# A change to a kernel

A Trainium2 kernel in raw Bass. Each change is traced through the code before it is run; then its result is given, and at the end why.

## The inputs

From the reference program:

~~~python
D_MODEL = 2048
BATCH = 1
SEQ = 256
DEPTH = 1
MIX_WIDTH = D_MODEL
ATTN_WIDTH = MIX_WIDTH // 2
LRU_WIDTH = MIX_WIDTH - ATTN_WIDTH
HEAD_DIM = 64
N_Q_HEADS = ATTN_WIDTH // HEAD_DIM
N_KV_HEADS = 4
Q_PER_KV = N_Q_HEADS // N_KV_HEADS
WINDOW = 128
BLOCK = 128
ROPE_THETA = 10000.0
LRU_BLOCK = 64
N_LRU_BLOCKS = LRU_WIDTH // LRU_BLOCK
CONV_WIDTH = 4
CONV_PAD_LEFT = 2
CONV_PAD_RIGHT = CONV_WIDTH - 1 - CONV_PAD_LEFT
LRU_C = 8.0
PEER_HEADS = 8
PEER_QDIM = 256
PEER_HALF = PEER_QDIM // 2
N_KEYS = 128
N_EXPERTS = N_KEYS * N_KEYS
PEER_TOPK = 16
PEER_CHUNK = 128
EPS = 1e-6
NEG = -1e30
Q_COLS = N_Q_HEADS * HEAD_DIM
KV_COLS = N_KV_HEADS * HEAD_DIM
IN_COLS = Q_COLS + 2 * KV_COLS + 2 * LRU_WIDTH
DEPTH_2 = 2
N_A_LAYERS = DEPTH_2 // 2
N_B_LAYERS = DEPTH_2 - N_A_LAYERS
SSD_EXPAND = 2
SSD_D_INNER = SSD_EXPAND * D_MODEL
SSD_HEAD_DIM = 64
SSD_N_HEADS = SSD_D_INNER // SSD_HEAD_DIM
SSD_N_GROUPS = 8
SSD_HEADS_PER_GROUP = SSD_N_HEADS // SSD_N_GROUPS
def setup_inputs(seed=0):
    out = dict(first_inputs(seed))
    for name, value in second_inputs(seed + 1).items():
        if name != "x":
            out[name + "_2"] = value
    return out
def setup_inputs(seed=0):
    import zlib
    import numpy as np
    out = dict(_drawn_inputs(seed))
    spreads = {}
    factors = {'sink': 8.0,
     'fwd_ba': 8.0,
     'fwd_bx': 8.0,
     'bwd_ba': 8.0,
     'bwd_bx': 8.0,
     'g_attn_out': 4.927,
     'g_lru_out': 5.356,
     'g_ffn': 8.0,
     'ada_b_2': 6.647,
     'ln_g_2': 3.938,
     'ln_b_2': 4.016,
     'a_conv_b_2': 8.0,
     'a_D_2': 8.0,
     'a_norm_g_2': 8.0}
    for name, (base, spread) in spreads.items():
        noise = np.random.default_rng([zlib.crc32(name.encode()), seed]).standard_normal(out[name].shape)
        drawn = base * np.exp(spread * noise) if base else spread * noise
        out[name] = __import__('jax').numpy.asarray(drawn.astype(out[name].dtype))
    for name, factor in factors.items():
        out[name] = (out[name] * factor).astype(out[name].dtype)
    return out
~~~

## The kernel

This version passes the check below. Parts that the changes do not touch are left out, as marked.

~~~python
from contextlib import ExitStack
import numpy as np
import concourse.bass as bass
from concourse import mybir
ALU = mybir.AluOpType
ACT = mybir.ActivationFunctionType
AX = mybir.AxisListType
F32 = mybir.dt.float32
F32R = mybir.dt.float32r
BF16 = mybir.dt.bfloat16
U32 = mybir.dt.uint32
ds = bass.ds
P = 128
S = 256
# ... lines 15 to 31 left out
ADA = 512
DI = 4096
SG, SN, SHEADS = 8, 128, 64
XC = DI // P
BC = XC + 2 * SG
# ... lines 37 to 64 left out
STREAM = [
# ... lines 66 to 68 left out
    ("xbc", 24), ("z", 16), ("a_out", 16), ("k2", 12), ("v2", 12), ("z2", 4), ("q2", 12), ("b_out", 4),
# ... lines 70 to 76 left out
ADA_STAGES = [("up1", 2), ("down0", 3), ("up2", 2), ("down1", 3), ("up3", 2), ("down3", 3),
              ("z", 3), ("a_out", 3), ("kv2", 3)]
ADA_SEGMENT = {"down0": 2, "down1": 4, "down3": 6, "z": 7, "a_out": 1, "kv2": 3}
# ... lines 80 to 88 left out
class Chain:
    def __init__(self, eng, sem):
        self.eng, self.sem, self.n = eng, sem, 0
# ... lines 92 to 98 left out
    def wait(self, back=0):
        n = self.n - back
        self.eng.wait_ge(self.sem, n if self.offset is None else self.offset + n)
# ... lines 102 to 104 left out
    def loop_from(self, j, first, per):
        self.start, self.per = self.n, per
        self.offset = j * per - first * per
# ... lines 108 to 111 left out
def build(nc, a, out):
    ctx = ExitStack()
    with ctx:
# ... lines 115 to 119 left out
        def sem(name):
            if name not in names:
                names[name] = ctx.enter_context(nc.semaphore(name))
            return names[name]
        PS = psum("PS", [P, 8, 512])
# ... lines 125 to 150 left out
        stat = sb("stat", [P, 16])
# ... lines 152 to 214 left out
        acc_up = sb("acc_up", [P, 2, ADA], F32, experts)
        acc_down = sb("acc_down", [P, 3, ADA], F32, experts)
        st2_hi = sb("st2_hi", [P, 2, S], F32R, experts)
        st2_lo = sb("st2_lo", [P, 2, S], F32R, experts)
        gate_sum = sb("gate_sum", [P, 2, EB, 8], F32, experts)
        experts.close()
        final = ExitStack()
        row = sb("row", [P, D], F32, final)
        final.close()
        peer.close()
        ssd = ExitStack()
        for_a = ExitStack()
        a_lo = sb("a_lo", [P, XC, S], F32R, for_a)
        a_gate = sb("a_gate", [P, D], F32, for_a)
        a_product = sb("a_product", [P, TT, TILE], F32, for_a)
        for_a.close()
        for_a = ExitStack()
        a_space = sb("a_space", [P, XC, S], F32, for_a)
        a_rows = sb("a_rows", [P, 2, D], F32, for_a)
        for_a.close()
        xbc = sb("xbc", [P, BC, S], F32, ssd)
        spreading = ExitStack()
        gate_space = sb("gate_space", [P, 2, D], F32, spreading)
        ada_a = sb("ada_a", [P, 3, ADA], F32, spreading)
        ada_acc_a = sb("ada_acc_a", [P, 3, ADA], F32, spreading)
        a_bn = sb("a_bn", [P, TT, 4, 6], F32, spreading)
        a_moments = sb("a_moments", [P, TT, 2], F32, spreading)
        gate_t = sb("gate_t", [KC, 2, P], F32, spreading)
# ... lines 243 to 248 stand in the diff
        causal = sb("causal", [P, 384], F32, ssd)
        dts = sb("dts", [SHEADS, 2, S], F32, ssd)
        zt = sb("zt", [P, 2, S], F32, ssd)
        dtn = sb("dtn", [P, TT, SHEADS], F32, ssd)
        acn = sb("acn", [P, TT, SHEADS], F32, ssd)
        for_dt = ExitStack()
        w_dt = sb("w_dt", [P, KC, SHEADS], F32, for_dt)
        for_dt.close()
        sq = sb("sq", [P, 4, S], F32, ssd)
        for_dt = ExitStack()
        w_dt_hi = sb("w_dt_hi", [P, KC, SHEADS], F32R, for_dt)
        w_dt_lo = sb("w_dt_lo", [P, KC, SHEADS], F32R, for_dt)
        for_dt.close()
        cbm = sb("cbm", [P, 2, 384], F32, ssd)
        ex = sb("ex", [P, 4, 384], F32, ssd)
        ada_z = sb("ada_z", [P, 3, ADA], F32, ssd)
        ada_acc_z = sb("ada_acc_z", [P, 3, ADA], F32, ssd)
        rg = sb("rg", [P, SG * S], F32, ssd)
        decay_rows = sb("decay_rows", [P, 4, S], F32, ssd)
        decay_kept = nc.dram_tensor("decay_kept", (SHEADS, S), F32).ap()
        ssd.close()
        dil = ExitStack()
        k2T = sb("k2T", [P, DG * DH, S], F32, dil)
        v2n = sb("v2n", [P, TT, DG * DH * P], F32, dil)
        xt2_hi = sb("xt2_hi", [P, KC, S], F32R, dil)
        xt2_lo = sb("xt2_lo", [P, KC, S], F32R, dil)
        cd = sb("cd", [P, CD.n], F32, dil)
        sm2 = sb("sm2", [P, 2, 8], F32, dil)
# ... lines 277 to 302 left out
        CHUNKS = {"down0": 0, "down1": 64, "down2": 128, "down3": 192, "a_out": 256}
# ... lines 304 to 315 left out
        def st(first, second, s):
            return (first if s < 2 else second)[:, s % 2, :]
# ... lines 318 to 342 left out
        def _(sp):
# ... lines 344 to 347 left out
            def weight(name, j, u, half=0):
                first = name == STREAM[0][0] and type(j) is int
                if not first:
                    sp.wait_ge(lo_done, 4 * (j + FIRST_BODY[name]) + u - 3)
                sp.dma_start(raw[:, u, :], tile_source(name, j, u, half)).then_inc(raw_loaded[u], 16)
            for name, n in STREAM:
                if name[:-1] == "down":
                    for half in range(2):
                        with sp.Fori(8 * half, 8 * half + 8) as j:
# ... lines 357 to 359 left out
                if name == "xbc":
                    with sp.Fori(0, 10) as j:
# ... lines 362 to 364 left out
                    sp.dma_start(decay_kept, dts[:, 1, :]).then_inc(sem("decay_stored"), 16)
                    with sp.Fori(10, n) as j:
# ... lines 367 to 374 left out
                with sp.Fori(start, n) as j:
# ... lines 376 to 384 left out
        def _(pool):
# ... lines 386 to 398 left out
            def lows(name, start=0, end=None):
                if start == 0:
                    pool.wait_ge(lo_done, 4 * (FIRST_BODY[name] + 1))
                with pool.Fori(start, end or NB[name]) as j:
# ... lines 403 to 415 left out
            def ada_tiles(stage, k, buffer):
                for q in range(3):
                    ada_tile(stage, ADA_SEGMENT[stage], k, q, q, buffer)
            for quarter in range(1, QUARTERS):
                with pool.Fori(0, 16) as k:
                    for slot, segment in enumerate((0, 5)):
                        ada_tile(f"up{quarter}", segment, k, quarter - 1, slot, ada)
                down = f"down{quarter - 1 if quarter < 3 else 3}"
                with pool.Fori(0, 16) as k:
                    ada_tiles(down, k, ada)
            pool.wait_ge(sem("peer_added"), 2 * QUARTERS)
            pool.dma_start(row[:, :], a["rows"][0].partition_broadcast(P)).then_inc(sem("rows_loaded"), 16)
            pool.dma_start(w_dt[:, :, :], a["w_dt"]).then_inc(sem("w_dt_loaded"), 16)
            pool.dma_start(causal[:, :], a["causal"]).then_inc(sem("w_dt_loaded"), 16)
            lows("xbc", 0, 14)
            pool.wait_ge(sem("decay_stored"), 16)
            for n in range(4):
                load_row(n)
            lows("xbc", 14)
            pool.wait_ge(sem("mod_done"), 6)
            ada_tiles("z", 0, ada_z)
            for n in range(4, SHEADS + 6):
                if n < SHEADS:
                    pool.wait_ge(sem("decays_read"), n - 3)
                    load_row(n)
                if n >= 6 and (n - 6) % 4 < 3 and (n - 6) // 4 < 15:
                    q = (n - 6) % 4
                    ada_tile("z", ADA_SEGMENT["z"], (n - 6) // 4 + 1, q, q, ada_z)
            pool.wait_ge(sem("sums_out"), SG)
# ... lines 445 to 453 stand in the diff
                pool.dma_start(a_rows[:, r, :], a["rows"][1 + r].partition_broadcast(P)).then_inc(sem("rows_loaded"), 16)
            pool.dma_start(cd[:, :], a["cd"]).then_inc(sem("distances_loaded"), 16)
            with pool.Fori(0, 16) as k:
                ada_tiles("kv2", k, ada_k)
            pool.wait_ge(tile_used, 4 * FIRST_BODY["b_out"])
            pool.dma_start(gate_row[:, :], gates_kept[1].partition_broadcast(P)).then_inc(sem("gate_loaded"), 16)
            pool.wait_ge(sem("head_product"), DH)
            for r in range(2):
                pool.dma_start(last_rows[:, r, :], a["rows"][3 + r].partition_broadcast(P))\
                    .then_inc(sem("rows_loaded"), 16)
        @block.tensor
        def _(pe):
            def three(o, w_h, w_l, x_h, x_l, start, stop):
                pe.matmul(o, w_h, x_h, start=start, stop=False, skip_group_check=True)
                pe.matmul(o, w_h, x_l, start=False, stop=False, skip_group_check=True)
                return pe.matmul(o, w_l, x_h, start=False, stop=stop, skip_group_check=True)
            def block_product(name, j, b, o, source=(xt_hi, xt_lo)):
                for h in range(2):
                    u = 2 * b + h
                    pe.wait_ge(lo_done, 4 * j + (4 * FIRST_BODY[name] + u + 1))
                    for k in range(8):
                        w = slice(k * P, k * P + P)
                        last = three(o, w_hi[:, u, w], w_lo[:, u, w],
                                     source[0][:, 8 * h + k, :], source[1][:, 8 * h + k, :],
                                     h == 0 and k == 0, h == 1 and k == 7)
                    last.then_inc(tile_used, 1)
            def channel_blocks(name, free, before):
                with pe.Fori(0, NB[name]) as j:
# ... lines 482 to 484 left out
            def turned_blocks(name, free, before, n, between=()):
# ... lines 486 to 497 left out
                for end, work in between:
                    if end > start:
                        with pe.Fori(start, end) as j:
# ... lines 501 to 505 left out
                with pe.Fori(start, NB[name]) as j:
# ... lines 507 to 509 left out
            def step_product():
                pe.wait_ge(sem("w_dt_split"), 2)
                for k in range(KC):
                    last = three(PS[0:SHEADS, 2, 0:S], w_dt_hi[:, k, :], w_dt_lo[:, k, :], xt_hi[:, k, :], xt_lo[:, k, :],
# ... lines 514 to 703 left out
            with pe.Fori(1, 12) as j:
# ... lines 705 to 712 left out
            with pe.Fori(12, 16) as j:
# ... lines 714 to 732 left out
            def up_stage(quarter, n_before):
# ... lines 734 to 747 left out
                with pe.Fori(1, 16) as j:
# ... lines 749 to 765 left out
            def down_stage(quarter, n_before, spreading, sums):
# ... lines 767 to 791 left out
                with pe.Fori(1, 7) as j:
# ... lines 793 to 804 left out
                with pe.Fori(9, 15) as j:
# ... lines 806 to 827 left out
            def turn_steps():
                pe.wait_ge(sem("decay_done"), 1)
                for tt in range(TT):
                    t = slice(tt * P, tt * P + P)
                    pe.transpose(PS[:, 3, tt * 64:tt * 64 + 64], dts[:, 0, t], ident[0:SHEADS, 0:SHEADS])
                    last = pe.transpose(PS[:, 3, P + tt * 64:P + tt * 64 + 64], dts[:, 1, t], ident[0:SHEADS, 0:SHEADS])
# ... lines 834 to 843 left out
            def cb_group(g):
# ... lines 845 to 847 left out
                pe.matmul(PS[:, bank, 0:S], xbc[:, g + XC, 0:P], xbc[:, g + XC + SG, :],
                          start=True, stop=True, skip_group_check=True)
                pe.matmul(PS[:, bank, S:S + P], xbc[:, g + XC, P:S], xbc[:, g + XC + SG, P:S],
                          start=True, stop=True, skip_group_check=True).then_inc(sem("cb_product"), 1)
            def group_sum(g, bank=2):
                pe.wait_ge(sem("chunks_summed"), g + 1)
                if g:
                    pe.wait_ge(sem("sums_out"), g)
                pe.matmul(PS[:, bank, 0:S], ones, sq[:, 0, :], start=True, stop=True, skip_group_check=True)\
                    .then_inc(sem("group_summed"), 1)
            def first_group():
                pe.wait_ge(sem("conv_read"), 2 + XC + SG + 1)
# ... lines 860 to 868 left out
                    pe.wait_ge(sem("xd_done"), 2 * g + 2)
                if b >= 2:
                    pe.wait_ge(sem("y_added"), b - 1)
                heads = [(slice(64 * r, 64 * r + 64), (2 * b + r) % 8 * 64, (2 * b + r) % 4) for r in range(2)]
                for rows, k, m in heads:
                    pe.matmul(PS[rows, 5 + b % 2, 0:S], xd[:, g % 2, 0, k:k + 64], ex[:, m, 0:S], start=True, stop=False,
                              skip_group_check=True)
                for rows, k, m in heads:
                    pe.matmul(PS[rows, 5 + b % 2, P:S], xd[:, g % 2, 1, k:k + 64], ex[:, m, S:S + P],
                              start=False, stop=True, skip_group_check=True).then_inc(sem("y_product"), 1)
            for n in range(SHEADS):
                g, k = divmod(n, 8)
                h, b = n % 2, n // 2
                if h == 0 and b >= 2:
                    pe.wait_ge(sem("z_taken"), b - 1)
                pe.wait_ge(lo_done, 4 * FIRST_BODY["z"] + n + 1)
                for kk in range(8):
                    w = slice(kk * P, kk * P + P)
                    last = three(PS[:, z_bank[b % 2], 0:S], w_hi[:, n % 4, w], w_lo[:, n % 4, w],
                                 xt_hi[:, 8 * h + kk, :], xt_lo[:, 8 * h + kk, :],
                                 h == 0 and kk == 0, h == 1 and kk == 7)
                last.then_inc(tile_used, 1)
                if h:
                    y_pair(b)
                if n == 0:
                    pe.wait_ge(sem("ssd_ready"), 1)
                    pe.wait_ge(dve_free, 2 + DVE_BLOCKS["xbc"] + BC)
                if k == 0 and g + 1 < SG:
# ... lines 897 to 903 stand in the diff
                if i < XC:
                    pieces = [(i, g * 512, 2 * tt + g, tt) for tt in range(TT) for g in range(2)]
                else:
                    part, pair = divmod(i - XC, XC // 2)
                    pieces = [(2 * pair + k, k * 512, 4 + 2 * part + tt, tt) for k in range(2) for tt in rows]
                pe.wait_ge(stage_lo_done, CHUNKS["a_out"] + pieces[-1][0] + 1)
                for chunk, c, bank, tt in pieces:
                    y_h, y_l = (st_hi, st_lo) if chunk < 2 else (a_hi, a_lo)
                    t, o = slice(tt * P, tt * P + P), PS[:, bank, :]
                    pe.matmul(o, y_h[:, chunk, t], w_hi[:, i % 4, c:c + 512], start=chunk == 0, stop=False,
                              skip_group_check=True)
                    pe.matmul(o, y_l[:, chunk, t], w_hi[:, i % 4, c:c + 512], start=False, stop=False,
                              skip_group_check=True)
                    last = pe.matmul(o, y_h[:, chunk, t], w_lo[:, i % 4, c:c + 512], start=False, stop=chunk == XC - 1,
                                     skip_group_check=True)
                return last
            def turn_gates():
                pe.wait_ge(sem("mod_done"), 9)
                for n in range(2):
                    last = pe.transpose(PS[0:KC, 7, n * P:n * P + P], mod[:, 48 * n + 32:48 * n + 48], ident)
                last.then_inc(sem("gates_turned"), 1)
            pe.wait_ge(sem("cb_done"), SG)
            pe.wait_ge(sem("xd_done"), 2 * SG)
            pe.wait_ge(sem("sums_out"), SG - 1)
            for i in range(4 * NB["a_out"] - 2):
                if i == XC:
                    pe.wait_ge(sem("z_taken"), XC)
                    pe.wait_ge(sem("sums_out"), SG)
                if i == XC + XC // 2:
# ... lines 933 to 939 stand in the diff
                    ada_sum("z", 3, ada_acc_z)
                if i == 6:
                    turn_gates()
            norm_tile(62, (0,))
            norm_tile(63, (0,)).then_inc(sem("first_rows"), 1)
            norm_tile(62, (1,)).then_inc(tile_used, 1)
            norm_tile(63, (1,)).then_inc(tile_used, 1)
            turn(3)
            turned_blocks("k2", act_free, ACT_BLOCKS["k2"], 3)
            ada_sum("a_out", 3, ada_acc_a)
            pe.wait_ge(act_free, 2 + ACT_BLOCKS["k2"] + 24)
            def turn_shifted(c):
                if c >= 4:
                    pe.wait_ge(xt_lo_done, 4 * KC + c - 3)
                for tt in range(TT):
                    last = pe.transpose(PS[:, 4 + c % 4, tt * P:tt * P + P], X[:, tt, c * P:c * P + P], ident)
                last.then_inc(xt_turned, 1)
            for g in range(2 * DG):
                if g >= 2:
                    pe.wait_ge(sem("v2_out"), g - 1)
                def between(i):
                    t = 8 * g + i
                    if t == 21:
                        pe.wait_ge(sem("mod_done"), 10)
                        ada_sum("kv2", 3, ada_acc_k)
                    if 26 <= t < 26 + KC:
                        if t == 26:
                            pe.wait_ge(sem("x4_done"), 1)
# ... lines 968 to 1055 left out
        def _(act):
            def high(body, u, first=False):
                act.wait_ge(raw_loaded[u], 16 * (body + 1))
                if not first:
                    act.wait_ge(tile_used, 4 * body + u - 3)
                act.activation(w_hi[:, u, :], raw[:, u, :], ACT.Copy).then_inc(hi_done, 1)
            def bodies(name, evac=None, start=0, n=None, last=False):
                n = NB[name] if n is None else n
                with act.Fori(start, start + n) as j:
# ... lines 1065 to 1091 left out
            def first_root():
                act.activation(stat[:, 10:11], stat[:, 11:12], ACT.Sqrt)
# ... lines 1094 to 1096 left out
            for tt in range(TT):
                act.wait_ge(x_loaded[tt], 16)
                act.activation(PS[:, 0:4, :].rearrange("p b n -> p (b n)"), X[:, tt, :], ACT.Square,
                               accum_out=stat[:, tt:tt + 1]).then_inc(sem("x_squared"), 1)
                act.wait_ge(sem("x_squared"), tt + 1)
            act.wait_ge(params_loaded, 16)
            root(stat[:, 2:4], stat[:, 0:2], 1.0 / D, "eps").then_inc(sem("rms_root"), 1)
            def first_high(c):
                if c % 4 == 2:
                    high(0, c // 4, first=True)
            turned(0, lambda c: pc[:, PC["g_mix"] + c:PC["g_mix"] + c + 1], ahead=first_high)
            act.wait_ge(sem("lam_ready"), 1)
            act.activation(spl[:, 1, :], spl[:, 1, :], ACT.Exp).then_inc(sem("lam_exp"), 1)
# ... lines 1110 to 1123 left out
            def decays(step):
# ... lines 1125 to 1127 left out
                if step % (2 * LC) < LC:
                    act.activation(aa[:, dr, c, :], rr[:, dr, c, :], ACT.Exp,
# ... lines 1130 to 1168 left out
            def probs(n):
# ... lines 1170 to 1172 left out
                act.activation(sm[:, n, 1, :], sm[:, n, 1, :], ACT.Exp).then_inc(sem("sink_exp"), 1)
                for i in range(4):
                    last = act.activation(pr[:, i, :], sc[:, i, :], ACT.Exp, bias=sm[:, n, 0, i:i + 1],
# ... lines 1176 to 1183 left out
            def row_squares(tt):
                act.wait_ge(sem("attn_out"), 4 * tt + 4)
                act.activation(y_scrap, yn[:, tt, :], ACT.Square, accum_out=stat[:, tt:tt + 1])\
# ... lines 1187 to 1207 left out
            root(stat[:, 2:4], stat[:, 0:2], 1.0 / QC, "eps").then_inc(sem("rms_root"), 1)
# ... lines 1209 to 1219 left out
            def half_squares(tt, half, before=0):
                act.wait_ge(sem("x_half"), before + 2 * half + tt + 1)
                act.activation(PS[:, 2 * tt:2 * tt + 2, :].rearrange("p b n -> p (b n)"),
                               X[:, tt, half * TILE:half * TILE + TILE], ACT.Square,
                               accum_out=stat[:, 14 * half + tt:14 * half + tt + 1]).then_inc(sem("x_squared"), 1)
# ... lines 1225 to 1240 left out
            root(stat[:, 2:4], stat[:, 0:2], 1.0 / D, "eps").then_inc(sem("rms_root"), 1)
# ... lines 1242 to 1259 left out
            act.activation(pick[:, :, :], pick[:, :, :], ACT.Exp).then_inc(sem("pick_exp"), 1)
# ... lines 1261 to 1270 left out
            def up_stage(quarter):
# ... lines 1272 to 1277 left out
                with act.Fori(0, 15) as j:
# ... lines 1279 to 1291 left out
            def down_stage(quarter, more=False):
# ... lines 1293 to 1297 left out
                with act.Fori(0, 7) as j:
# ... lines 1299 to 1305 left out
                with act.Fori(9 if quarter == 3 else 8, 15) as j:
# ... lines 1307 to 1312 left out
                        stage_hid(quarter + 1, u, u)
            up_stage(1)
            down_stage(0)
            up_stage(2)
            down_stage(1)
            up_stage(3)
            down_stage(2, more=True)
            down_stage(3)
            half_squares(0, 1, 4)
            high(FIRST_BODY["xbc"], 2)
            half_squares(1, 1, 4)
            act.wait_ge(sem("sums_added"), 2)
            root(stat[:, 2:4], stat[:, 0:2], 1.0 / D, "eps").then_inc(sem("rms_root"), 1)
            high(FIRST_BODY["xbc"], 3)
            act.wait_ge(sem("mod_done"), 6)
            act.wait_ge(sem("gain_done"), 1)
            balanced(2, gain, mod[:, 0:KC])
            act.sem_inc(sem("conv_read"), 2)
            def silu(i, b):
                act.wait_ge(sem("conv_done"), i + 1)
                act.activation(one(xbc, i), cbuf[:, b, :], ACT.Silu,
                               bias=pc[:, ds(i + PC["a_conv_b"], 1)]).then_inc(sem("conv_read"), 1)
            def convolved_body(j):
                for u in range(4):
                    high(j + (FIRST_BODY["xbc"] + 1), u)
                    if u >= 2:
                        silu(2 * j + (u - 2), u - 2)
            act.wait_ge(sem("w_dt_loaded"), 32)
# ... lines 1341 to 1347 stand in the diff
                convolved_body(j)
            act.wait_ge(sem("decay_done"), 1)
            act.wait_ge(sem("dt_turned"), 1)
            act.activation(dtn[:, :, :].rearrange("p a s -> p (a s)"), PS[:, 3, 0:P], ACT.Copy)
            act.activation(acn[:, :, :].rearrange("p a s -> p (a s)"), PS[:, 3, P:2 * P], ACT.Copy)\
                .then_inc(sem("dtn_done"), 1)
            with act.Fori(8, NB["xbc"]) as j:
                convolved_body(j)
            act.wait_ge(sem("conv_read"), BC + 2)
            act.wait_ge(sem("dtn_done"), 1)
            act.sem_inc(sem("ssd_ready"), 1)
            def decay_exp(n):
                act.wait_ge(sem(f"decay_loaded{n % 4}"), 16 * (n // 4 + 1))
                if n >= 4:
                    act.wait_ge(sem("y_product"), n // 2 * 2 - 2)
                e, row = ex[:, n % 4, :], decay_rows[:, n % 4, :]
                act.activation(e[:, 0:S], row, ACT.Relu, scale=-1.0, bias=acn[:, 0, n:n + 1])
                act.activation(e[:, S:384], row[:, P:S], ACT.Relu, scale=-1.0, bias=acn[:, 1, n:n + 1])\
                    .then_inc(sem("decays_read"), 1)
                act.wait_ge(sem("decays_read"), n + 1)
                act.activation(e, e, ACT.Exp, scale=-1.0).then_inc(sem("decays_taken"), 1)
            def squares(g, chunks, gated):
                act.wait_ge(sem("y_gated"), gated)
                return act.activation(sq[:, chunks, :], xbc[:, 4 * g + chunks.start:4 * g + chunks.stop, :], ACT.Square)
            decay_exp(0)
            for n in range(SHEADS):
                g, k = divmod(n, 8)
                if n + 1 < SHEADS:
                    decay_exp(n + 1)
                high(FIRST_BODY["z"] + n // 4 + 1, n % 4)
                if n % 2:
                    b = n // 2
                    act.wait_ge(tile_used, 4 * FIRST_BODY["z"] + n + 1)
                    if b >= 2:
                        act.wait_ge(sem("y_gated"), b - 1)
                    act.activation(zt[:, b % 2, :], PS[:, z_bank[b % 2], 0:S], ACT.Tanh, scale=0.5).then_inc(act_free, 1)
                if k == 3 and g:
                    squares(g - 1, slice(0, 4), 4 * g).then_inc(sem("group_squared"), 1)
                if n == 57:
                    act.wait_ge(sem("root_inverted"), 4)
                    act.activation(rg[:, 0:4 * S], rg[:, 0:4 * S], ACT.Sqrt).then_inc(sem("group_root"), 1)
                if n == 61:
                    act.wait_ge(sem("ssd_normed"), 2)
                    for s in range(2):
                        act.activation(st_hi[:, s, :], xbc[:, s, :], ACT.Copy).then_inc(stage_hi_done, 1)
                if n == 62:
                    squares(SG - 1, slice(0, 2), XC - 2)
            squares(SG - 1, slice(2, 4), XC).then_inc(sem("group_squared"), 1)
            f = FIRST_BODY["a_out"]
            act.wait_ge(tile_used, 4 * f)
            for i in range(4 * NB["a_out"]):
                for c in ((2, 3) if i == 0 else (i + 3,)):
                    if c < XC:
                        act.wait_ge(sem("ssd_normed"), c + 1)
                        act.activation(a_hi[:, c, :], xbc[:, c, :], ACT.Copy).then_inc(stage_hi_done, 1)
                high(f + 1 + i // 4, i % 4)
                if i == 4:
                    act.wait_ge(sem("root_inverted"), SG)
                    act.activation(rg[:, 4 * S:], rg[:, 4 * S:], ACT.Sqrt).then_inc(sem("group_root"), 1)
                if i == 7:
                    act.wait_ge(sem("gates_turned"), 1)
                    act.activation(gate_t[:, :, :], PS[0:KC, 7, 0:2 * P].rearrange("p (n c) -> p n c", c=P), ACT.Copy)\
                        .then_inc(sem("gates_out"), 1)
            act.wait_ge(sem("ln_moments"), 1)
            root(stat[:, 6:8], a_moments[:, :, 1], 1.0, "ln_eps").then_inc(sem("ln_root"), 1)
            act.wait_ge(sem("ln_scale"), 1)
            def normed_columns(c):
                if c in PIECE_AT:
                    columns = slice(PIECE_AT[c] * 512, PIECE_AT[c] * 512 + 512)
                    act.activation(X[:, 0, columns], X[:, 0, columns], ACT.Identity, scale=stat[:, 8:9], bias=stat[:, 2:3])\
                        .then_inc(sem("x_normed"), 1)
            balanced(3, pc[:, PC["ln_g"]:PC["ln_g"] + KC], pc[:, PC["ln_b"]:PC["ln_b"] + KC], normed_columns)
            bodies("k2", lambda i, b: act.activation(
                one(k2T, i), PS[:, b, 0:S], ACT.Copy).then_inc(act_free, 1))
            f = FIRST_BODY["v2"]
            def values_out(g):
                act.wait_ge(tile_used, 4 * f + 8 * g + 8)
# ... lines 1425 to 1452 left out
            def head_exp(h):
                act.wait_ge(sem("head_max"), h + 1)
                act.activation(sc2[:, 0:384], sc2[:, 0:384], ACT.Exp, bias=sm2[:, h % 2, 2:3],
                               accum_out=sm2[:, h % 2, 4:5])
                act.activation(sc2[:, 384:1152], sc2[:, 384:1152], ACT.Exp, bias=sm2[:, h % 2, 3:4],
# ... lines 1458 to 1490 left out
            root(stat[:, 6:8], moments[:, :, 1], 1.0, "ln_eps").then_inc(sem("ln_root"), 1)
        @block.vector
        def _(dve):
# ... lines 1494 to 1498 left out
            def bodies(name, evac=None):
                with dve.Fori(0, NB[name]) as j:
# ... lines 1501 to 1509 left out
            def banks(first, n):
                return PS[:, first:first + n, :].rearrange("p b n -> p (b n)")
# ... lines 1512 to 1524 left out
                        dve.wait_ge(xt_lo_done, KC * n + c - 1)
                    link.post(dve.tensor_scalar(xtmp[:, c % 2, :], PS[:, c % 8, 0:S], scale(c), bias(c),
                                                ALU.mult, ALU.add))
                shifted(0)
                for c in range(KC):
                    if c + 1 < KC:
                        shifted(c + 1)
                    link.wait(1 if c + 1 < KC else 0)
                    dve.tensor_tensor(xt_lo[:, c, :], xtmp[:, c % 2, :], xt_hi[:, c, :].bitcast(F32), ALU.subtract)\
                        .then_inc(xt_lo_done, 1)
            def balanced(n, scale, bias, ahead=None):
                for c in range(KC):
                    if ahead:
                        ahead(c)
                    if c % 2 == 0:
                        dve.wait_ge(xt_hi_done, KC * n + c + 1)
                        if c:
                            dve.wait_ge(xt_lo_done, KC * n + c - 1)
                        link(dve.tensor_scalar(xtmp[:, 0, :], PS[:, c % 8, 0:S], scale[:, c:c + 1], bias[:, c:c + 1],
                                               ALU.mult, ALU.add))
                    else:
                        dve.wait_ge(sem("xt_full"), 8 * (n - 2) + c // 2 + 1)
                        dve.wait_ge(xt_hi_done, KC * n + c + 1)
                    dve.tensor_tensor(xt_lo[:, c, :], xtmp[:, c % 2, :], xt_hi[:, c, :].bitcast(F32), ALU.subtract)\
                        .then_inc(xt_lo_done, 1)
            def row_norms(n):
                dve.wait_ge(sem("rms_root"), n)
                link(dve.reciprocal(stat[:, 12:14], stat[:, 2:4]))
# ... lines 1553 to 1573 stand in the diff
                    part()
            def convolve(o, src, weight, centre):
                link(dve.tensor_scalar(o, src, weight(centre), None, ALU.mult))
                for t in range(4):
                    d = t - centre
                    if d < 0:
                        link(dve.scalar_tensor_tensor(o[:, -d:S], src[:, 0:S + d], weight(t), o[:, -d:S], ALU.mult, ALU.add))
                    if d > 0:
                        link(dve.scalar_tensor_tensor(o[:, 0:S - d], src[:, d:S], weight(t), o[:, 0:S - d], ALU.mult, ALU.add))
            dve.memset(stat[:, 11:12], 1.0).then_inc(sem("root_operand"), 1)
            dve.sem_inc(dve_free, 2)
            dve.wait_ge(consts_loaded, 16)
            dve.wait_ge(params_loaded, 16)
            row_norms(1)
            def first_low(c):
                if c % 4 == 3:
                    low(0, c // 4)
            turned(0, lambda c: pc[:, PC["g_mix"] + c:PC["g_mix"] + c + 1], ahead=first_low)
            lam = pc[:, PC["lam"]:PC["lam"] + 2 * LC]
            link(dve.tensor_scalar(spl[:, 0, :], lam, -1.0, None, ALU.mult))
            dve.scalar_tensor_tensor(spl[:, 1, :], lam, -1.0, lam, ALU.mult, ALU.min).then_inc(sem("lam_ready"), 1)
            dve.wait_ge(sem("lam_exp"), 1)
            softplus(spl[:, 5, :], spl[:, 0, :], spl[:, 1, :], spl[:, 2, :], spl[:, 3, :], spl[:, 4, :])
            link(dve.tensor_scalar(half_b[:, :], pc[:, PC["gate_b"]:PC["gate_b"] + 4 * LC], 0.5, None, ALU.mult))
            link(dve.tensor_scalar(spl[:, 6, :], spl[:, 5, :], 8.0, None, ALU.mult))
            dve.tensor_scalar(spl[:, 7, :], spl[:, 5, :], -8.0, None, ALU.mult).then_inc(sem("spl_done"), 1)
            def recurrent(i, b):
                convolve(one(convT, i), PS[:, b, 0:S], lambda t: pc[:, ds(4 * i + (PC["conv_w"] + t), 1)], 2)
# ... lines 1602 to 1728 left out
            dve.tensor_tensor(stat[:, 0:2], stat[:, 0:2], stat[:, 14:16], ALU.add).then_inc(sem("sums_added"), 1)
# ... lines 1730 to 1799 left out
            def key_rows(n, n_before, base, r, first=False):
                if not first:
                    dve.wait_ge(sem("gates_spread"), n + (n_before + 1))
                def match(o, first, w, row):
                    shape = [P, 4, w, 2]
                    return dve.tensor_tensor(o, iota2[:, first:first + w, :].unsqueeze(1).to_broadcast(shape),
# ... lines 1806 to 1830 left out
            def mod_add(first, n, column, sums):
                dve.wait_ge(sem("ada_summed"), sums)
                return dve.tensor_tensor(mod[:, first:first + n], PS[:, 7, column:column + n],
                                         pc[:, PC["ada_b"] + first:PC["ada_b"] + first + n], ALU.add)
            def up_stage(quarter, n_before, next_spread=None):
# ... lines 1836 to 1846 left out
                with dve.Fori(0, 3) as j:
# ... lines 1848 to 1851 left out
                with dve.Fori(3, 15) as j:
# ... lines 1853 to 1885 left out
            def down_stage(quarter, n_before=0, spreading=False, sums=None, products=True, next_spread=None, more=False):
# ... lines 1887 to 1902 left out
                first = 1 if spreading else 3
                with dve.Fori(0, first) as j:
# ... lines 1905 to 1911 left out
                with dve.Fori(first, 7) as j:
# ... lines 1913 to 1915 left out
                with dve.Fori(8, 15) as j:
# ... lines 1917 to 1942 left out
            for r in range(2):
                key_rows(r, 0, 0, r, first=True)
            dve.wait_ge(lo_done, 4 * (FIRST_BODY["up0"] + POOL_BODIES + 1))
            with dve.Fori(POOL_BODIES, NB["up0"]) as j:
# ... lines 1947 to 1958 left out
            dve.tensor_tensor(stat[:, 0:2], stat[:, 0:2], stat[:, 14:16], ALU.add).then_inc(sem("sums_added"), 1)
# ... lines 1960 to 1963 left out
            link(dve.tensor_copy(rstd3, stat[:, 12:14]))
            dve.wait_ge(sem("gain_done"), 1)
            def last_down_work(c):
                if c == 8:
                    low(FIRST_BODY["xbc"], 3)
                if c in (10, 12):
                    ada_product("down3", 15, c // 2 - 4, ada, acc_down)
            balanced(2, gain, mod[:, 0:KC], last_down_work)
            dve.wait_ge(sem("w_dt_high"), 1)
            for half in range(2):
                k = slice(half * 8, half * 8 + 8)
                dve.tensor_tensor(w_dt_lo[:, k, :], w_dt[:, k, :], w_dt_hi[:, k, :].bitcast(F32), ALU.subtract)\
                    .then_inc(sem("w_dt_split"), 1)
            def convolved_body(j):
                for b in range(2):
                    i = 2 * j + b
                    dve.wait_ge(tile_used, 4 * j + (4 * FIRST_BODY["xbc"] + 2 * b + 2))
                    dve.wait_ge(sem("conv_read"), i + 1)
                    convolve(cbuf[:, b, :], PS[:, b, 0:S], lambda t: pc[:, ds(4 * i + (PC["a_conv_w"] + t), 1)], 3)
                    dve.sem_inc(dve_free, 1)
                    dve.sem_inc(sem("conv_done"), 1)
            def rows_scaled(tt):
                dve.wait_ge(sem("rows_loaded"), 16)
                dve.scalar_tensor_tensor(X[:, tt, :], X[:, tt, :], rstd3[:, tt:tt + 1],
                                         row[:, :], ALU.mult, ALU.mult).then_inc(sem("x3_done"), 1)
            hp = slice(0, SHEADS)
            convolved_body(0)
            dve.wait_ge(sem("dt_product"), 1)
            link(dve.tensor_scalar(dtt[:, 1, :], PS[hp, 2, 0:S], pc[hp, PC["dt_bias"]:PC["dt_bias"] + 1], None, ALU.add))
            dve.scalar_tensor_tensor(dtt[:, 0, :], dtt[:, 1, :], -1.0, dtt[:, 1, :], ALU.mult, ALU.min).then_inc(sem("dt_abs"), 1)
# ... lines 1994 to 2008 stand in the diff
                rows_scaled(tt)
            with dve.Fori(6, 22) as j:
                link.loop_from(j, 6, 8)
                convolved_body(j)
            link.end(16)
            def scaled_group(g):
                dve.wait_ge(sem("xs_turned"), g + 1)
                if g >= 2:
                    dve.wait_ge(sem("y_product"), 8 * (g - 1))
                for tt in range(TT):
                    dve.tensor_tensor(xd[:, g % 2, tt, :].rearrange("p (h d) -> p h d", d=64),
                                      PS[:, (0 if g else 5) + tt, :].rearrange("p (h d) -> p h d", d=64),
                                      dtn[:, tt, 8 * g:8 * g + 8].unsqueeze(2).to_broadcast([P, 8, 64]), ALU.mult)\
                        .then_inc(sem("xd_done"), 1)
            def masked_group(g):
                dve.wait_ge(sem("cb_product"), g + 1)
                dve.tensor_tensor(cbm[:, g % 2, :], PS[:, 0 if g else 4, 0:384], causal[:, :], ALU.mult)\
                    .then_inc(sem("cb_done"), 1)
            dve.wait_ge(sem("dtn_done"), 1)
            scaled_group(0)
            dve.wait_ge(sem("w_dt_loaded"), 32)
            masked_group(0)
            with dve.Fori(22, NB["xbc"]) as j:
                link.loop_from(j, 22, 8)
                convolved_body(j)
            link.end(2)
            dve.wait_ge(sem("ssd_ready"), 1)
            link(dve.memset(ada_acc_z[:, :, :], 0.0))
# ... lines 2037 to 2054 left out
                    .then_inc(sem("y_gated"), 1)
# ... lines 2056 to 2059 left out
            def inverted_sum(g, bank=2):
                dve.wait_ge(sem("group_summed"), g + 1)
                o = rg[:, S * g:S * g + S]
                dve.tensor_scalar(o, PS[:, bank, 0:S], 1.0 / 512, LN_EPS, ALU.mult, ALU.add).then_inc(sem("sums_out"), 1)
                dve.wait_ge(sem("sums_out"), g + 1)
# ... lines 2065 to 2071 left out
            def chunk_low(c):
                dve.wait_ge(stage_hi_done, CHUNKS["a_out"] + c + 1)
# ... lines 2074 to 2081 left out
            for n in range(SHEADS):
# ... lines 2083 to 2085 left out
                if n + 1 < SHEADS:
# ... lines 2087 to 2090 left out
                if n == 63:
                    inverted_sum(SG - 2)
# ... lines 2093 to 2097 left out
                if k == 2 and g + 1 < SG:
# ... lines 2099 to 2101 left out
                if k == 6 and g + 1 < SG:
                    masked_group(g + 1)
                if k == 7 and g and g < SG - 1:
# ... lines 2105 to 2110 left out
            chunk_sums(SG - 1)
# ... lines 2112 to 2117 left out
            f = FIRST_BODY["a_out"]
            A_PARTS = ((0, 1024, 0, 2), (1024, 512, 4, 1), (1536, 512, 6, 1))
            def part_product(part, tt):
                first, n, bank, step = A_PARTS[part]
# ... lines 2122 to 2126 left out
                link(dve.tensor_tensor(a_product[:, tt, 0:n], banks(bank + step * tt, step), a_gate[:, first:first + n], ALU.mult))
            def part_added(part, tt):
                first, n, bank, step = A_PARTS[part]
                x = X[:, tt, first:first + n]
                link(dve.scalar_tensor_tensor(x, x, ALPHA, a_product[:, tt, 0:n], ALU.mult, ALU.add))
            def part_moments(part, tt):
                first, n, bank, step = A_PARTS[part]
                for c in range(first // 512, (first + n) // 512):
# ... lines 2135 to 2141 left out
            products_at = [int(i >= 4 and i < 62 and i % 6 != 5) for i in range(4 * NB["a_out"])]
            for i in range(4 * NB["a_out"]):
# ... lines 2144 to 2150 left out
                if i == 2:
                    inverted_sum(SG - 1, 5)
# ... lines 2153 to 2156 left out
                for _ in range(products_at[i]):
                    ada_product("a_out", products // 3, products % 3, ada_a, ada_acc_a)
# ... lines 2159 to 2170 left out
            link(dve.reciprocal(stat[:, 8:10], stat[:, 6:8]))
            dve.scalar_tensor_tensor(stat[:, 2:4], a_moments[:, :, 0], -1.0, stat[:, 8:10], ALU.mult, ALU.mult)\
                .then_inc(sem("ln_scale"), 1)
            def normed_columns(c):
                if c in PIECE_AT:
                    columns = slice(PIECE_AT[c] * 512, PIECE_AT[c] * 512 + 512)
                    dve.tensor_scalar(X[:, 1, columns], X[:, 1, columns], stat[:, 9:10], stat[:, 3:4], ALU.mult, ALU.add)\
# ... lines 2178 to 2193 left out
            def product_bodies(name, start, end, first_k):
                with dve.Fori(start, end) as j:
# ... lines 2196 to 2314 left out
            link(dve.tensor_scalar(stat[:, 2:4], moments[:, :, 0], -1.0, None, ALU.mult))
            dve.wait_ge(sem("rows_loaded"), 80)
            def centred(tt, half):
                c = slice(half * TILE, half * TILE + TILE)
                link.post(dve.scalar_tensor_tensor(X[:, tt, c], X[:, tt, c], stat[:, 2 + tt:3 + tt], last_rows[:, 0, c],
                                                   ALU.add, ALU.mult))
            def finished(tt, half):
                c = slice(half * TILE, half * TILE + TILE)
                dve.scalar_tensor_tensor(X[:, tt, c], X[:, tt, c], stat[:, 8 + tt:9 + tt], last_rows[:, 1, c],
# ... lines 2324 to 2327 left out
            link(dve.reciprocal(stat[:, 8:10], stat[:, 6:8]))
# ... lines 2329 to 2335 left out
def lay_out(i):
# ... lines 2337 to 2360 left out
    o["w_dt"] = c(a_in[:, DI + BC * P:].reshape(KC, P, SHEADS).transpose(1, 0, 2))
    w = i["a_out_w_2"][0].reshape(XC, P, D)
    narrow = w[:, :, TILE:].reshape(XC // 2, 2, P, 2, 512).transpose(3, 0, 2, 1, 4).reshape(XC, P, TILE)
    o["a_out"] = c(np.concatenate([w[:, :, :TILE], narrow]))
# ... lines 2365 to 2447 left out
~~~

## The check

Each version is built for the chip and then run in the instruction-level simulator with its race detector on. The run must end, and the outputs must be finite and agree with the reference within bounds. A version can fail by a data race, a semaphore race, a deadlock, NaN or inf, wrong values, a read of memory that it has not written, or a refusal by the build. The simulator fills memory that was never written with NaN and refuses most reads of bytes that still belong to an earlier tile. The race detector takes semaphore waits and drains, with what follows from them, as order. Queue order serves between TensorE's matmuls and transposes, except in the row-tile case below; on another engine it does not order a compute instruction's write after an earlier compute instruction's read, whatever the distance. It also counts as data races, when nothing orders them, two engines on one PSUM bank and 32-partition quadrant, reads included; two matmuls from different row tiles of one tiling mode into one bank and quadrant; and two Pool instructions in which different Q7 cores both read or both write the same 16 partitions, the cores being counted from each operand's start partition. A wait on an engine's compute instruction covers its earlier compute instructions. Most reads of SBUF or PSUM bytes last written under another tensor's name are refused, padding included.

## Change 1, to the kernel above

~~~diff
--- before.py
+++ after.py
@@ -243,6 +243,7 @@
         spreading.close()
         stepping = ExitStack()
         dtt = sb("dtt", [SHEADS, 5, S], F32, stepping)
+        dtp = PS[0:SHEADS, 4:6, :].rearrange("p b (i s) -> p (b i) s", s=S)
         cbuf = sb("cbuf", [P, 2, S], F32, stepping)
         stepping.close()
         xd = sb("xd", [P, 2, TT, 512], F32, ssd)
@@ -445,9 +446,11 @@
             ada_tiles("a_out", 0, ada_a)
             pool.wait_ge(sem("gates_out"), 1)
             pool.dma_start(gates_kept.rearrange("n (c p) -> c n p", p=P), gate_t[:, :, :]).then_inc(sem("gates_stored"), 16)
+            for k in (1, 2):
+                ada_tiles("a_out", k, ada_a)
             pool.wait_ge(sem("gates_stored"), 16)
             pool.dma_start(a_gate[:, :], gates_kept[0].partition_broadcast(P)).then_inc(sem("gate_loaded"), 16)
-            with pool.Fori(1, 16) as k:
+            with pool.Fori(3, 16) as k:
                 ada_tiles("a_out", k, ada_a)
             pool.wait_ge(sem("ln_moments"), 1)
             for r in range(2):
@@ -897,7 +900,7 @@
                     turn_group(g + 1)
                 if k == 4 and g + 1 < SG:
                     cb_group(g + 1)
-                if k == (6 if g + 1 < SG else 5) and g:
+                if k == 6 and g:
                     group_sum(g - 1)
             def norm_tile(i, rows=range(TT)):
                 pe.wait_ge(lo_done, 4 * FIRST_BODY["a_out"] + i + 1)
@@ -933,7 +936,7 @@
                     pe.wait_ge(sem("y_added"), XC)
                     pe.wait_ge(sem("gates_out"), 1)
                 norm_tile(i).then_inc(tile_used, 1)
-                if i == 1:
+                if i == 3:
                     pe.wait_ge(sem("y_added"), XC - 1)
                     group_sum(SG - 1, 5)
                     pe.wait_ge(sem("z_taken"), XC - 1)
@@ -1341,7 +1344,7 @@
             act.activation(w_dt_hi[:, :, :], w_dt[:, :, :], ACT.Copy).then_inc(sem("w_dt_high"), 1)
             convolved_body(0)
             act.wait_ge(sem("dt_abs"), 1)
-            act.activation(dtt[:, 0, :], dtt[:, 0, :], ACT.Exp).then_inc(sem("dt_exp"), 1)
+            act.activation(dtp[:, 0, :], dtt[:, 0, :], ACT.Exp).then_inc(sem("dt_exp"), 1)
             act.activation(stat[0:SHEADS, 12:13], pc[0:SHEADS, PC["a_log"]:PC["a_log"] + 1], ACT.Exp)\
                 .then_inc(sem("dt_exp"), 1)
             with act.Fori(1, 8) as j:
@@ -1553,21 +1556,24 @@
                 for tt in range(TT):
                     last = dve.tensor_scalar(diag[:, tt, :], ident, stat[:, 12 + tt:13 + tt], None, ALU.mult)
                 last.then_inc(sem("diag_done"), 1)
-            def softplus_parts(o, x, e, t1, t2, t3):
+            def softplus_parts(o, x, e, t1, t2, t3, twin=None):
                 def first():
                     link(dve.tensor_scalar(t1, e, 2.0, None, ALU.add))
                     link(dve.reciprocal(t1, t1))
+                    if twin is not None:
+                        link(dve.tensor_tensor(twin, t1, e, ALU.mult))
                     link(dve.tensor_tensor(t1, t1, e, ALU.mult))
-                    link(dve.tensor_tensor(t2, t1, t1, ALU.mult))
+                    link(dve.tensor_tensor(t2, t1, t1 if twin is None else twin, ALU.mult))
                     link(dve.tensor_scalar(t3, t2, 1.0 / 17, None, ALU.mult))
                     for n in range(15, 9, -2):
                         link(dve.scalar_tensor_tensor(t3, t3, 1.0 / n, t2, ALU.add, ALU.mult))
                 def second():
                     for n in range(9, 1, -2):
                         link(dve.scalar_tensor_tensor(t3, t3, 1.0 / n, t2, ALU.add, ALU.mult))
-                    link(dve.scalar_tensor_tensor(t3, t3, 1.0, t1, ALU.add, ALU.mult))
-                    link(dve.tensor_scalar(t1, x, 0.0, None, ALU.max))
-                    link(dve.scalar_tensor_tensor(o, t3, 2.0, t1, ALU.mult, ALU.add))
+                    other = t1 if twin is None else twin
+                    link(dve.scalar_tensor_tensor(t3, t3, 1.0, other, ALU.add, ALU.mult))
+                    link(dve.tensor_scalar(other, x, 0.0, None, ALU.max))
+                    link(dve.scalar_tensor_tensor(o, t3, 2.0, other, ALU.mult, ALU.add))
                 return first, second
             def softplus(*operands):
                 for part in softplus_parts(*operands):
@@ -1994,15 +2000,16 @@
             convolved_body(1)
             mod_add(36, 12, 0, 6).then_inc(sem("mod_done"), 1)
             dve.wait_ge(sem("dt_exp"), 2)
-            first, second = softplus_parts(dts[:, 0, :], dtt[:, 1, :], dtt[:, 0, :], dtt[:, 2, :], dtt[:, 3, :], dtt[:, 4, :])
+            first, second = softplus_parts(dts[:, 0, :], dtt[:, 1, :], dtp[:, 0, :], dtt[:, 0, :], dtp[:, 2, :], dtt[:, 2, :],
+                                           dtp[:, 1, :])
             first()
             convolved_body(2)
             second()
             link(dve.tensor_scalar(stat[hp, 13:14], stat[hp, 12:13], -1.0, None, ALU.mult))
             convolved_body(3)
-            link(dve.tensor_scalar(dtt[:, 2, :], dts[:, 0, :], stat[hp, 13:14], None, ALU.mult))
-            link(dve.memset(dtt[:, 3, :], 1.0))
-            dve.tensor_tensor_scan(dts[:, 1, :], dtt[:, 3, :], dtt[:, 2, :], 0.0, ALU.mult, ALU.add)\
+            link(dve.tensor_scalar(dtp[:, 0, :], dts[:, 0, :], stat[hp, 13:14], None, ALU.mult))
+            link(dve.memset(dtt[:, 0, :], 1.0))
+            dve.tensor_tensor_scan(dts[:, 1, :], dtt[:, 0, :], dtp[:, 0, :], 0.0, ALU.mult, ALU.add)\
                 .then_inc(sem("decay_done"), 1)
             for tt in range(TT):
                 convolved_body(4 + tt)
~~~

### Trace

1. The diff, hunk by hunk.
- New view `dtp`: PS[0:64, 4:6, :] as four slots of 256 fp32. Slots 0 and 1 are bank 4, slot 2 is the first half of bank 5.
- Pool: the a_out tiles for k = 1, 2 move ahead of the `gates_stored` wait, and the loop starts at 3.
- PE, z stage: `group_sum(g - 1)` for g = 7 moves from k = 5 (n = 61) to k = 6 (n = 62). It reads `sq[:, 0, :]` and writes bank 2.
- PE, a_out: `group_sum(SG - 1, 5)` and `ada_sum("z", ...)` move from i = 1 to i = 3.
- ACT: the dt Exp writes `dtp[:, 0]` instead of `dtt[:, 0]`.
- DVE: `softplus_parts` gains `twin`; the other softplus call keeps twin = None.
- DVE: the operands of the dt softplus and the scan are redistributed over dtt and dtp.

2. Is `dtp` a legal view? PS is [P, 8, 512]. The steps of b and i are 512 and 256 with i of count 2, so (b i) merges to step 256, count 4. Each slot stays inside one bank, and all accesses are fp32. Legal.

3. Does any DVE instruction take two PSUM tensor inputs? The Trainium skill's PSUM page says the second would read as zeros. Here e = dtp0, t1 = dtt0, t2 = dtp2, t3 = dtt2, twin = dtp1.
- `tensor_tensor(twin, t1, e)`: SBUF and PSUM. `tensor_tensor(t1, t1, e)`: the same.
- `tensor_tensor(t2, t1, twin)`: SBUF and PSUM.
- `scalar_tensor_tensor(t3, t3, 1.0 / n, t2)`: SBUF and PSUM.
- With other = dtp1, `t3, other` is SBUF and PSUM; the max reads dtt1 in SBUF.
- The scan reads dtt0 in SBUF and dtp0 in PSUM.
Each has one PSUM input at most.

4. Do the values stay the same? `twin` is written while t1 still holds the reciprocal, so twin = e/(e+2), and t1 then becomes the same. t2 is the square. In `second` the final multiply uses twin, which nothing has overwritten; max(x, 0) then replaces it. The scan gets ones and dt times -A as before. The values agree, and every slot is written before it is read.

5. Are banks 4 and 5 free? `balanced(2)` last uses them at c = 12 and 13; DVE waits `xt_hi_done` through c = 15, and ACT waits `dt_abs` before its write. Then DVE waits `dt_exp` 2. Meanwhile the convolutions use banks 0 and 1, the step product bank 2, the turned steps bank 3, mod_add bank 7. PE's next printed user is `first_group`, behind `conv_read` 2+32+8+1 = 43, meaning chunk 40, body 20. The scan precedes body 4 on DVE, whose linked waits follow it. The body of `turn_group` is left out, but its printed consumer, `scaled_group(0)`, comes after body 21. No conflict shows.

6. Is `dtt[:, 0]` safe for DVE to overwrite? ACT's read ends in `dt_exp`, and DVE waits for 2. The later xd[:, 0] overlays dtt, whose allocated size is unchanged. Closed by `dve.wait_ge(sem("dt_exp"), 2)`.

7. Can the Pool move deadlock? Products fall at i = 4, 6, 7, 8, 9, 10, 12, ... If a tile waits for the previous product of its slot (`ada_tile`'s body is left out), the k = 2 tiles need products 3 to 5, done at i = 10. The gate row is then loaded, well before the first part of the a_out product is complete at i = 31. Product 9 needs k = 3, which follows without a cycle. The `gates_stored` wait still stands before the read of `gates_kept`.

8. Can i = 3 deadlock? DVE at i = 2 runs `inverted_sum(SG - 1, 5)`, which waits `group_summed` 8, now posted after norm_tile(3). That tile needs weight tile 3 of body f, whose high half ACT makes at n = 63, and chunk 3, whose high half ACT makes at i = 0. ACT's i = 3 `high` needs tile_used 4f+4, which norm_tile(3) posts first. ACT's root at i = 4 waits for root_inverted 8. DVE's low halves are in lines left out; no printed line closes a cycle. Bank 5 is guarded by y_added 31, and `turn_gates` is still later, at i = 6. Pool overwrites `sq` space with ada_a only after sums_out 8.

9. Now the z-stage move: g = 7, k = 6, n = 62. PE's order at n = 62 is: 24 matmuls with `last.then_inc(tile_used, 1)`, no y_pair as h = 0, then `group_sum(6)` reading `sq[:, 0, :]`. Its waits are chunks_summed 7 and sums_out 6. DVE's `inverted_sum(SG - 2)` at n = 63 needs only this, so there is no deadlock.

10. Who next writes `sq[:, 0, :]`? For groups before the last, ACT's `squares(g - 1, ...)` at k = 3 of the following group is far behind. The last group is different: `if n == 62: squares(SG - 1, slice(0, 2), XC - 2)` writes sq[:, 0:2]. Does ACT wait for group_sum(6) first? ACT's waits up to there are:
- decay_exp(63): y_product 63//2*2-2 = 60, posted at PE n = 59.
- high(FIRST_BODY z + 16, 2): tile_used 4F+64+2-3 = 4F+63, posted by the last matmul of n = 62.
- squares: y_gated 30, DVE's gating of pair b = 29, whose product is from PE n = 59.
Before the change group_sum(6) stood in n = 61, ahead of the matmul that posts 4F+63, so that wait covered it. Now it stands just after that matmul, and the wait covers nothing of it.

11. Could y_gated 30 supply the order? Only if DVE posts it after `inverted_sum(SG - 2)`, the waiter on group_summed 7 at n = 63. The gating lines are partly left out. The printed waits need pair 4g-1 gated for ACT's k = 3, and pair 29 for ACT's n = 62; a DVE gating one pair behind would post 30 at n = 61, before the inversion. `group_summed` is not waited by ACT in any printed line, and `root_inverted` 4 at n = 57 is older. So ACT's write of sq[:, 0] and PE's read of it are unordered unless the gating lags by two pairs.

12. Weighing. The PSUM softplus, the Pool reorder and the i = 3 move close on printed lines as far as those go. The fault is the write-after-read on `sq[:, 0, :]` between ACT's squares at n = 62 and PE's group_sum(6), whose old cover by tile_used 4F+63 is lost. The remaining doubt is where DVE posts y_gated 30. The forecast is a data race.

Verdict before the run: it fails with a data race (chance of passing: 27 in 100).

### Result

The version failed with a data race.

~~~text
RaceCondition: Single-core race (core 0)
WRITE(sq) without proper synchronization with prior op READ(sq) which is PE instruction #16961, but this WRITE is only synchronized with PE instructions through #16960.
Prior Instruction I-9686 :  PE Matmult wait:S[sums_out]>=6 out=[dt.float32@PS_set+1024:[[4096, 128], [1, 256]]] in=[dt.float32@sq_set:[[1024, 128], [1, 256]], dt.float32@cc_set+128:[[400, 128], [1, 128]]] start_tensor_calc=True stop_tensor_calc=True tile_size=(128, 128) tile_position=(0, 0)  update:S[group_summed]++1
Current Instruction I-16304 : ACT Activation wait:S[y_gated]>=30 out=[dt.float32@sq_set:[[1024, 128], [1, 512]]] in=[dt.float32@xbc_set+7168:[[12288, 128], [1, 512]], 0, 1, 0] func=ActivationFunctionType.Square 
~~~

## Trying a fix

Steps 10 and 12 found this fault. I-9686 is `group_sum(6)`, #16961, reading `sq[:, 0, :]`; I-16304 is ACT's `squares(SG - 1, slice(0, 2), XC - 2)`, ordered only through #16960. ACT must wait for `group_summed` 7, which keeps the later k = 6 placement.

~~~diff
--- before.py
+++ after.py
@@ -1395,4 +1395,5 @@
                         act.activation(st_hi[:, s, :], xbc[:, s, :], ACT.Copy).then_inc(stage_hi_done, 1)
                 if n == 62:
+                    act.wait_ge(sem("group_summed"), SG - 1)
                     squares(SG - 1, slice(0, 2), XC - 2)
             squares(SG - 1, slice(2, 4), XC).then_inc(sem("group_squared"), 1)
~~~

The seventh increment belongs to `group_sum(6)`, so its read ends before the squares start. In the kernel before the change, that sum preceded the `tile_used` count ACT already awaited at n = 62, so its inputs cannot need later ACT work and no cycle forms. The eighth increment follows on PE. The remaining risk is the move to i = 3, whose low halves and accumulators lie partly in left-out lines and which the race may have hidden. Chance of passing: 83 in 100.

The patched version passed the check.

The run confirms that a wait on `group_summed` 7 before the squares at n = 62 closes the race and builds no cycle; the patched version was not run on a chip. It cures the fault and keeps the whole change. It gives up only the freedom of ACT's squares to start before `group_sum(6)` has ended. Putting that sum back at k = 5 for the last group would also serve. No hunk was tested alone.

## Why change 1 failed

The check's statement that a wait on an engine's compute instruction covers its earlier compute instructions decides the case: it says nothing of a later one. The passing kernel ran `group_sum(6)` at k = 5 (n = 61), before the last z matmul of n = 62, so the `tile_used` wait in ACT's `high` covered the read.

The Trainium skill's overview calls unsynced concurrent access to the same memory a real hazard. If ACT's squares land before `group_sum(6)` has read `sq[:, 0, :]`, it sums squares of the last group. How often the timing goes wrong is not run.

The trace in hindsight. Steps 9 and 10 decided it, and the recount agrees with their numbers.

Step 11 left open where DVE posts `y_gated` 30, since the gating lines are left out, and its one-pair lag was a guess; the message settles that this wait does not order the read. Step 10's list of ACT's waits is not complete: among others it leaves out `ssd_normed` 2 at n = 61, which DVE posts in left-out lines. The message shows that none of them orders the read. Steps 7 and 8 rested partly on the left-out body of `ada_tile` and the left-out DVE lines, and step 5 on the body of `turn_group`. The patched version keeps the PSUM operands, the Pool reorder and the i = 3 move, so the check accepts them together. The patched run shows no second fault.

To carry over. When a read moves later on one engine, recount every other engine's wait that guarded the next overwrite of that buffer: a semaphore posted by an instruction now in front of the read no longer covers it.
